# A change to a kernel

A Trainium2 kernel in Tile. Each change is traced through the code before it is run; then its result is given, and at the end why.

## The inputs

From the reference program:

~~~python
D_MODEL = 2048
BATCH = 1
SEQ = 512
DEPTH = 2
D_MIX = D_MODEL
W_GROUP = D_MIX // 4
ROPE_THETA = 500000.0
NORM_EPS = 1e-6
Q_BLOCK = 128
MLA_HEADS = 4
MLA_NOPE = 128
MLA_ROPE = 64
MLA_V = W_GROUP // MLA_HEADS
MLA_Q_LORA = 512
MLA_KV_LORA = 256
S5_GROUP = 16
S5_GROUPS = W_GROUP // S5_GROUP
S5_STATE = 64
S5_DT_MIN = 0.001
S5_DT_MAX = 0.1
RWKV_HEAD = 64
RWKV_HEADS = W_GROUP // RWKV_HEAD
RWKV_DECAY_LORA = 64
RWKV_ICL_LORA = 64
RWKV_GN_EPS = 64e-5
DIFF_HEADS = 4
DIFF_QK = W_GROUP // (2 * DIFF_HEADS)
DIFF_V = 2 * DIFF_QK
DIFF_ROT = DIFF_QK // 4
DIFF_SUBLN_EPS = 1e-5
N_RWKV = 3 * W_GROUP + RWKV_DECAY_LORA + RWKV_ICL_LORA
PROJ_SIZES = (MLA_Q_LORA, MLA_KV_LORA, MLA_ROPE,
              W_GROUP,
              N_RWKV,
              W_GROUP, W_GROUP, W_GROUP,
              D_MIX)
RWKV_SIZES = (W_GROUP, W_GROUP, W_GROUP, RWKV_DECAY_LORA, RWKV_ICL_LORA)
N_IN = sum(PROJ_SIZES)
kernel_name = 'hymba_style_mla_s5_rwkv7_diffattn'
~~~

The reference program's inputs, by name, type and shape:

~~~text
x: float32 [1, 512, 2048]
positions: int32 [1, 512]
norm_g: float32 [2, 2048]
w_in: float32 [2, 2048, 6592]
w_out: float32 [2, 2048, 2048]
mla_q_norm_g: float32 [2, 512]
mla_kv_norm_g: float32 [2, 256]
mla_w_uq: float32 [2, 512, 768]
mla_w_ukv: float32 [2, 256, 1024]
s5_a_re: float32 [2, 32, 64]
s5_a_im: float32 [2, 32, 64]
s5_log_dt: float32 [2, 32]
s5_b_re: float32 [2, 32, 64, 16]
s5_b_im: float32 [2, 32, 64, 16]
s5_c_re: float32 [2, 32, 16, 64]
s5_c_im: float32 [2, 32, 16, 64]
s5_d: float32 [2, 512]
s5_w_glu: float32 [2, 512, 512]
s5_b_glu: float32 [2, 512]
rwkv_mu: float32 [2, 1664]
rwkv_w0: float32 [2, 512]
rwkv_w2: float32 [2, 64, 512]
rwkv_a0: float32 [2, 512]
rwkv_a2: float32 [2, 64, 512]
rwkv_k_k: float32 [2, 512]
rwkv_k_a: float32 [2, 512]
rwkv_r_k: float32 [2, 8, 64]
rwkv_ln_g: float32 [2, 512]
rwkv_ln_b: float32 [2, 512]
diff_lq1: float32 [2, 64]
diff_lk1: float32 [2, 64]
diff_lq2: float32 [2, 64]
diff_lk2: float32 [2, 64]
diff_subln_g: float32 [2, 128]
final_norm_g: float32 [2048]
~~~

## The kernel

This version passes the check below. Parts that the changes do not touch are left out, as marked.

~~~python
import math
from contextlib import ExitStack
import numpy as np
import concourse.bass as bass
import concourse.tile as tile
from concourse import mybir
from concourse._compat import with_exitstack
F32 = mybir.dt.float32
F32R = mybir.dt.float32r
I32 = mybir.dt.int32
AF = mybir.ActivationFunctionType
ALU = mybir.AluOpType
AX = mybir.AxisListType
PSUM = bass.MemoryType.PSUM
DRAM = bass.MemoryType.DRAM
S = 512
DEPTH = 2
EPS = 1e-6
THETA = 500000.0
KAPPA = 0.5 * math.exp(-0.5)
MAGIC = 12582912.0
TWO_PI = 2.0 * math.pi
ORDER = (
    [("lo", 0)]
    + [(n, p) for p in range(2) for n in "rkv"]
    + [("u", t) for t in range(4)]
    + [(n, p) for p in range(2, 4) for n in "rkv"]
    + [("ckv", 0), ("ckv", 1), ("kr", 0)]
    + [("cq", t) for t in range(4)]
    + [("qd", t) for t in range(4)]
    + [("kd", t) for t in range(4)]
    + [("vd", t) for t in range(4)]
    + [("gate", t) for t in (4, 5, 6, 7, 8, 9, 0, 1, 2, 3, 10, 11, 12, 13, 14, 15)]
)
NMT = len(ORDER)
PASS = 1 / 2400.0
# ... lines 37 to 42 stand in the diff
        "qd": 3008, "kd": 3520, "vd": 4032, "gate": 4544}
_c = 0
CC = {}
for _n, _w in (("ident", 128), ("bones", 128), ("maskS", 128), ("neg", 128), ("reset", 512),
               ("qidx", 64), ("bo2", 2), ("one", 2), ("invm", 1), ("invd", 1), ("ssin", 1),
               ("sg", 1), ("mhalf", 32), ("e", 32)):
    CC[_n] = (_c, _w)
    _c += _w
NCC = _c
PV = {}
_c = 0
for _n, _w in (("norm_g", 16), ("mu", 13), ("w0", 4), ("a0", 4), ("k_k", 4), ("k_a", 4),
               ("r_k", 4), ("ln_g", 4), ("ln_b", 4), ("d", 4), ("b_glu", 4), ("qg", 4),
               ("kvg", 2), ("subg", 1), ("lam", 256)):
    PV[_n] = (_c, _w)
    _c += _w
NPV = _c
ST = {}
_c = 0
for _n, _w in (("pr", 36), ("pi", 36), ("m8", 4), ("b1", 64), ("b2", 64), ("c1", 64), ("c2", 64)):
    ST[_n] = (_c, _w)
    _c += _w
NST = _c
def consts():
    c = np.zeros((128, NCC), np.float32)
    def put(n, a):
        o, w = CC[n]
        c[:, o:o + w] = a
    p = np.arange(128)
    put("ident", np.eye(128))
    put("bones", (p[:, None] // 64 == p[None, :] // 64))
    s, t = p[:, None] % 64, p[None, :] % 64
    put("maskS", np.where(p[None, :] < 64, s < t, s <= t))
    put("neg", np.where(p[None, :] > p[:, None], -1e30, 0.0))
    put("reset", np.broadcast_to((np.arange(512) % 64 != 0), (128, 512)))
    put("qidx", np.broadcast_to(np.arange(64), (128, 64)))
    put("bo2", (p[:, None] // 64 == np.arange(2)[None, :]))
    put("one", 1.0)
    inv_m = THETA ** (-np.arange(0, 64, 2) / 64)
    inv_d = THETA ** (-np.arange(0, 16, 2) / 16)
    put("invm", inv_m[p % 32][:, None])
    put("invd", inv_d[p % 8][:, None])
    put("ssin", np.where(p % 64 < 32, -1.0, 1.0)[:, None])
    put("sg", np.where(p < 64, -1.0, 1.0)[:, None])
    put("mhalf", -0.5)
    put("e", np.float32(math.e))
    return c
class Clock:
    def __init__(self, nc):
        self.nc, self.t, self.tasks, self.done = nc, 0.0, [], set()
    def matmul(self, out, lhsT, rhs, **kw):
        self.t += rhs.free_size() * PASS * (1 if rhs.dtype == F32R else 4)
        return self.nc.tensor.matmul(out, lhsT=lhsT, rhs=rhs, **kw)
    def transpose(self, out, in_, identity):
        self.t += out.free_size() * PASS * 2
        return self.nc.tensor.transpose(out, in_, identity)
    def spawn(self, gen, prio):
        self.tasks.append([self.t, prio, len(self.tasks), gen])
        self.tasks.sort(key=lambda x: x[1])
# ... lines 102 to 125 left out
        while not all(k in self.done for k in keys):
            yield 2.0
    def par(self, gens, width):
        gens, on = iter(gens), []
        while True:
            while len(on) < width:
                g = next(gens, None)
                if g is None:
                    break
                on.append([self.t, g])
            if not on:
                return
            x = min(on, key=lambda x: x[0])
            if x[0] > self.t:
                yield x[0] - self.t
                continue
            try:
                x[0] = self.t + next(x[1])
            except StopIteration:
                on.remove(x)
@with_exitstack
def trunk(ctx, tc, io, KT=16, depth=DEPTH):
    nc = tc.nc
    V, A, G, SP = nc.vector, nc.scalar, nc.gpsimd, nc.sync
    PE = Clock(nc)
# ... lines 151 to 157 left out
    ring = ctx.enter_context(pool("ring"))
    zp = ctx.enter_context(pool("zp"))
# ... lines 160 to 167 left out
    def C(n, a=0, b=None):
        o, w = CC[n]
        return cc[:, o + a:o + (w if b is None else b)]
    ident, bones, maskS = C("ident"), C("bones"), C("maskS")
# ... lines 172 to 178 left out
    s5tab = dram("s5tab", [depth, 4, 128, 2, 512])
    s5sm = dram("s5sm", [depth, 4, 128, 2 * NST])
    def weights(pl, src, n, bufs, first=0, into=None):
        w = WCOL
        with tc.high_priority(offset=first) if first else ExitStack():
            raw = pl.tile([128, w], F32, tag="raw", name="raw", bufs=bufs[0])
            SP.dma_start(out=raw[:, :n], in_=src)
            wh, wl = into or (pl.tile([128, w], F32R, tag=t, name=t, bufs=bufs[1]) for t in ("wh", "wl"))
            A.copy(out=wh[:, :n], in_=raw[:, :n])
            V.tensor_sub(out=wl[:, :n], in0=raw[:, :n], in1=wh[:, :n])
        return wh, wl
    def three(ps, ah, al, bh, bl, first, last):
        PE.matmul(ps, lhsT=al, rhs=bh, start=first, stop=False)
        PE.matmul(ps, lhsT=ah, rhs=bl, start=False, stop=False)
        PE.matmul(ps, lhsT=ah, rhs=bh, start=False, stop=last)
    def big(srcs, nk, rh, rl, pss, pl=ring, bufs=(3, 3), before=None):
        for k0 in range(0, nk, 4):
            n = min(4, nk - k0)
            for src, ps in zip(srcs, pss):
                wh, wl = weights(pl, src[:, k0 * 128:(k0 + n) * 128], n * 128, bufs, 1 if before else AHEAD)
# ... lines 199 to 205 left out
    def small(pl, src, nk, rh, rl, ps, bufs=(1, 2)):
        wh, wl = weights(pl, src, nk * 128, bufs)
# ... lines 208 to 213 left out
        V.tensor_scalar(out=k, in0=ang, scalar1=1.0 / TWO_PI, scalar2=MAGIC, op0=ALU.mult, op1=ALU.add)
        V.tensor_scalar(out=k, in0=k, scalar1=MAGIC, scalar2=None, op0=ALU.subtract)
# ... lines 216 to 220 left out
        V.tensor_scalar(out=ang, in0=ang, scalar1=3.1415925, scalar2=-3.1415925, op0=ALU.min, op1=ALU.max)
    def sincos(r, s, c, scale=1.0):
        A.activation(out=s, in_=r, func=AF.Sin, scale=scale)
        A.activation(out=c, in_=r, func=AF.Sin, scale=0.5 * scale)
        A.activation(out=c, in_=c, func=AF.Square)
        V.tensor_scalar(out=c, in0=c, scalar1=-2.0, scalar2=1.0, op0=ALU.mult, op1=ALU.add)
    def rope_tables(pl):
        posi = pl.tile([128, S], I32, name="posi")
        SP.dma_start(out=posi, in_=io["positions"].partition_broadcast(128))
        posf = pl.tile([128, S], F32, name="posf")
        V.tensor_copy(out=posf, in_=posi)
        for n, (inv, j) in enumerate((("invm", 0), ("invd", 2))):
            yield 4.0
            ang = pl.tile([128, S], F32, name="ang", tag="ang")
            V.tensor_scalar(out=ang, in0=posf, scalar1=C(inv), scalar2=None, op0=ALU.mult)
# ... lines 236 to 239 left out
            if n == 0:
                V.tensor_scalar(out=s, in0=s, scalar1=C("ssin"), scalar2=None, op0=ALU.mult)
# ... lines 242 to 250 left out
    def s5_tables(pl, l):
        def t32(n):
            return pl.tile([128, 32], F32, name="s" + n, tag="s" + n)
        par = pl.tile([128, 96], F32, name="s5par", tag="s5par")
        SP.dma_start(out=par, in_=io["s5p"][l])
        lr, li, ldt = par[:, 0:32], par[:, 32:64], par[:, 64:96]
        V.tensor_scalar(out=lr, in0=lr, scalar1=-1e-4, scalar2=None, op0=ALU.min)
        dt, mag, th, tmp, t2 = (t32(n) for n in ("dt", "mag", "th", "tmp", "t2"))
        delta = (1.0 - math.log(float(np.float32(math.e))))
        def exp_(out, x):
            G.tensor_tensor(out=out, in0=C("e"), in1=x, op=ALU.pow)
# ... lines 262 to 264 left out
        V.tensor_tensor(out=tmp, in0=dt, in1=lr, op=ALU.mult)
        exp_(mag, tmp)
        yield 4.0
        V.tensor_tensor(out=th, in0=dt, in1=li, op=ALU.mult)
# ... lines 269 to 276 left out
        V.tensor_tensor(out=pr[:, 1], in0=mag, in1=cs, op=ALU.mult)
        V.tensor_tensor(out=pi[:, 1], in0=mag, in1=sn, op=ALU.mult)
# ... lines 279 to 284 left out
        V.tensor_tensor(out=m8, in0=mag, in1=mag, op=ALU.mult)
        V.tensor_tensor(out=m8, in0=m8, in1=m8, op=ALU.mult)
        V.tensor_tensor(out=m8, in0=m8, in1=m8, op=ALU.mult)
        yield 4.0
        den, nr, fr, fi = t32("den"), t32("nr"), t32("fr"), t32("fi")
        V.tensor_tensor(out=den, in0=lr, in1=lr, op=ALU.mult)
        V.tensor_tensor(out=tmp, in0=li, in1=li, op=ALU.mult)
        V.tensor_tensor(out=den, in0=den, in1=tmp, op=ALU.add)
        V.reciprocal(out=den, in_=den)
        V.tensor_scalar(out=nr, in0=pr[:, 1], scalar1=1.0, scalar2=None, op0=ALU.subtract)
        V.tensor_tensor(out=fr, in0=nr, in1=lr, op=ALU.mult)
        V.tensor_tensor(out=tmp, in0=pi[:, 1], in1=li, op=ALU.mult)
        V.tensor_tensor(out=fr, in0=fr, in1=tmp, op=ALU.add)
        V.tensor_tensor(out=fr, in0=fr, in1=den, op=ALU.mult)
        V.tensor_tensor(out=fi, in0=pi[:, 1], in1=lr, op=ALU.mult)
        V.tensor_tensor(out=tmp, in0=nr, in1=li, op=ALU.mult)
        V.tensor_tensor(out=fi, in0=fi, in1=tmp, op=ALU.subtract)
        V.tensor_tensor(out=fi, in0=fi, in1=den, op=ALU.mult)
        V.tensor_scalar(out=fi, in0=fi, scalar1=C("sg"), scalar2=None, op0=ALU.mult)
        yield 4.0
        thi, tlo = t32("thi"), t32("tlo")
        V.tensor_scalar(out=thi, in0=th, scalar1=8.0 / TWO_PI, scalar2=None, op0=ALU.mult)
        V.tensor_scalar(out=tmp, in0=thi, scalar1=MAGIC, scalar2=MAGIC, op0=ALU.add, op1=ALU.subtract)
        V.tensor_tensor(out=tlo, in0=thi, in1=tmp, op=ALU.subtract)
        mg = MAGIC / 2 ** 17
        V.tensor_scalar(out=thi, in0=tlo, scalar1=mg, scalar2=mg, op0=ALU.add, op1=ALU.subtract)
        V.tensor_tensor(out=tlo, in0=tlo, in1=thi, op=ALU.subtract)
        for q in range(4):
            g0 = 8 * q
            yield 4.0
            sm = pl.tile([128, 2, NST], F32, name="ssm", tag="ssm", bufs=2)
# ... lines 316 to 318 left out
            def smv(n):
                o, w = ST[n]
                return sm[:, :, o:o + w]
# ... lines 322 to 338 left out
            SP.dma_start(out=s5sm[l, q], in_=sm.rearrange("p h n -> p (h n)"))
            yield 4.0
            qb = C("qidx").unsqueeze(1).to_broadcast([128, 8, 64])
# ... lines 342 to 345 left out
            G.tensor_tensor(out=tq, in0=qb, in1=hb, op=ALU.mult)
            V.tensor_scalar(out=tr, in0=tq, scalar1=MAGIC, scalar2=MAGIC, op0=ALU.add, op1=ALU.subtract)
            G.tensor_tensor(out=tq, in0=tq, in1=tr, op=ALU.subtract)
            G.tensor_tensor(out=tr, in0=qb, in1=lb, op=ALU.mult)
# ... lines 350 to 353 left out
            sincos(tq, cs2[:, 1], cs2[:, 0], scale=6.2831850)
            V.tensor_scalar(out=cs2[:, 1], in0=cs2[:, 1], scalar1=C("sg"), scalar2=-1.0,
                            op0=ALU.mult, op1=ALU.mult)
            SP.dma_start(out=s5tab[l, q], in_=cs2.rearrange("p a g q -> p a (g q)"))
    def absorb(sp, k, x, pvt, sqs):
        g = pvt[:, PV["norm_g"][0] + k:PV["norm_g"][0] + k + 1]
        with tc.high_priority(offset=AHEAD):
            A.activation(out=XH[:, k], in_=x, func=AF.Copy, scale=g)
# ... lines 362 to 365 left out
        A.activation(out=sq, in_=src, func=AF.Square)
        if not first:
            G.tensor_tensor(out=sqs, in0=sqs, in1=sq, op=ALU.add)
    def colsum(sqs):
        ps = pb()
        for t in range(4):
            PE.matmul(ps[:, 2 * t:2 * t + 2], lhsT=sqs[:, t * 128:(t + 1) * 128], rhs=C("one"),
# ... lines 373 to 375 left out
        ps = pb()
# ... lines 377 to 379 left out
        A.copy(out=r, in_=ps)
        return r
    def norm_col(lp, sqs, n, eps, name, res):
        ms = lp.tile([128, 4], F32, name=name + "m", tag=name + "m")
        V.tensor_scalar(out=ms, in0=colsum(sqs), scalar1=1.0 / n, scalar2=eps, op0=ALU.mult, op1=ALU.add)
        col = lp.tile([128, 4], F32, name=name + "c", tag=name + "c")
        G.tensor_tensor(out=col, in0=ms, in1=C("mhalf", 0, 4), op=ALU.pow)
        yield 2.0
        res += [col, rows_of(lp, col, name + "r")]
    def z_tile(ps, mu, rxr, out):
        zr = zp.tile([128, S + 1], F32, name="zr", tag="zr", bufs=1)
        G.memset(zr[:, 0:1], 0.0)
        with tc.high_priority(offset=AHEAD):
# ... lines 393 to 395 left out
        V.scalar_tensor_tensor(out=out, in0=d, scalar=mu, in1=zr[:, 1:], op0=ALU.mult, op1=ALU.add)
    def rwkv_two(rp, P, l, d, lo_, z, yD):
# ... lines 398 to 406 left out
        for s in range(2):
# ... lines 408 to 416 left out
            A.activation(out=sq, in_=k, func=AF.Square, scale=P("k_k", p))
            cs = tmp()
            A.activation(out=cs, in_=psw, func=AF.Tanh, scale=0.5, bias=P("w0h", p))
            V.tensor_scalar(out=cs, in0=cs, scalar1=-KAPPA, scalar2=-KAPPA, op0=ALU.mult, op1=ALU.add)
            cum = tmp()
            V.tensor_tensor_scan(out=cum, data0=C("reset"), data1=cs, initial=0.0, op0=ALU.mult, op1=ALU.add)
            E = rp.tile([128, 8, 65], F32, name="E", tag="E")
            G.memset(E[:, :, 0:1], 1.0)
            A.activation(out=E[:, :, 1:65], in_=c3(cum), func=AF.Exp)
            Ei = tmp()
            A.activation(out=Ei, in_=cum, func=AF.Exp, scale=-1.0)
            a = tmp()
            A.activation(out=a, in_=psa, func=AF.Tanh, scale=0.5, bias=P("a0h", p))
# ... lines 430 to 432 left out
            for t in range(4):
                PE.matmul(pn[:, 2 * t:2 * t + 2], lhsT=sq[:, t * 128:(t + 1) * 128], rhs=C("bo2"),
# ... lines 435 to 446 left out
            G.tensor_tensor(out=rn, in0=nm, in1=C("mhalf", 0, 8), op=ALU.pow)
# ... lines 448 to 503 left out
        X = rp.tile([64, 32, 32], F32, name="X", tag="rk")
        for s in range(2):
            for h in range(2):
                SP.dma_start(out=X[32 * s + 16 * h:32 * s + 16 * h + 16],
                             in_=nDs[s][32 * h:32 * h + 32, :, 32 * h:32 * h + 32].rearrange("s y t -> y s t"))
        for j in range(30, 0, -1):
            n = 31 - j
            t2 = X2[:, 0:j * n].rearrange("p (s t) -> p s t", t=n)
            V.tensor_tensor(out=t2, in0=X[:, 0:j, j:j + 1].to_broadcast([64, j, n]),
                            in1=X[:, j:j + 1, j + 1:32].to_broadcast([64, j, n]), op=ALU.mult)
            V.tensor_tensor(out=X[:, 0:j, j + 1:32], in0=X[:, 0:j, j + 1:32], in1=t2, op=ALU.add)
        V.memset(X.rearrange("p s t -> p (s t)")[:, 0:1024:33], 1.0)
        zD = dram(f"zD{l}{d}", [64, 32, 32])
        SP.dma_start(out=zD, in_=X)
# ... lines 518 to 547 left out
        for c in range(8):
# ... lines 549 to 556 left out
            with tc.high_priority(offset=AHEAD):
# ... lines 558 to 573 left out
            for s in range(2):
                T = TS[s]
                with tc.high_priority(offset=AHEAD):
# ... lines 577 to 587 left out
            with tc.high_priority(offset=AHEAD):
# ... lines 589 to 604 left out
        V.tensor_reduce(out=m, in_=O16, axis=AX.X, op=ALU.add)
        V.tensor_scalar(out=m, in0=m, scalar1=-1.0 / 64, scalar2=None, op0=ALU.mult)
        V.tensor_tensor(out=O16, in0=O16, in1=m.unsqueeze(2).to_broadcast([128, 16, 64]), op=ALU.add)
        vr = rp.tile([128, 16], F32, name="vr", tag="vr")
        for j in range(2):
            sq = tmp()
            A.activation(out=sq, in_=O[:, 4 * j:4 * j + 4].rearrange("p c h v -> p (c h v)"), func=AF.Square)
            V.tensor_reduce(out=vr[:, 8 * j:8 * j + 8], in_=sq.rearrange("p (a v) -> p a v", v=64), axis=AX.X,
                            op=ALU.add)
        V.tensor_scalar(out=vr, in0=vr, scalar1=1.0 / 64, scalar2=64e-5, op0=ALU.mult, op1=ALU.add)
        rs = rp.tile([128, 16], F32, name="rs", tag="rs")
        G.tensor_tensor(out=rs, in0=vr, in1=C("mhalf", 0, 16), op=ALU.pow)
        V.tensor_tensor(out=O16, in0=O16, in1=rs.unsqueeze(2).to_broadcast([128, 16, 64]), op=ALU.mult)
# ... lines 618 to 628 left out
    def staged(ps, dst, rxr=None, phase=False):
        t = zp.tile([128, S], F32, name="stg", tag="stg", bufs=2)
        with tc.high_priority(offset=AHEAD):
# ... lines 632 to 638 left out
        SP.dma_start(out=dst, in_=t.rearrange("p (i q) -> p i q", i=8) if phase else t)
    def phases(d):
        return d.rearrange("(i c) (g q) -> (c g) i q", i=8, g=8)
    def s5_unit(sp, l, e, uD, ysD):
        t, hf = e // 2, e % 2
        def t2(n, bufs=2):
            return sp.tile([128, 4, 64], F32, name=n, tag=n, bufs=bufs)
        def t3(n, j, bufs=2):
            return sp.tile([128, 4, j, 16], F32, name=n, tag=n, bufs=bufs)
        sm = sp.tile([128, NST], F32, name="sm", tag="sm", bufs=2)
        SP.dma_start(out=sm, in_=s5sm[l, t, :, hf * NST:(hf + 1) * NST])
        tab = sp.tile([128, 2, 4, 64], F32, name="tab", tag="tab", bufs=2)
        SP.dma_start(out=tab.rearrange("p a g q -> p a (g q)"), in_=s5tab[l, t, :, :, 256 * hf:256 * hf + 256])
        U8 = t2("U8")
        gq = slice(256 * hf, 256 * hf + 256)
        SP.dma_start(out=U8.rearrange("p g q -> p (g q)"), in_=uD[t, :, gq])
        def smv(n):
            o, w = ST[n]
            return sm[:, o:o + w]
# ... lines 658 to 663 left out
        G.tensor_scalar(out=prs, in0=pr, scalar1=C("sg"), scalar2=-1.0, op0=ALU.mult, op1=ALU.mult)
# ... lines 665 to 668 left out
        V.tensor_tensor(out=CA, in0=bj(prs), in1=bc(c1, 9), op=ALU.mult)
        V.tensor_tensor(out=W, in0=bj(pi), in1=bc(c2, 9), op=ALU.mult)
        V.tensor_tensor(out=CA, in0=CA, in1=W, op=ALU.subtract)
        AB, W = t3("AB", 8), t3("W", 9)
        prs = sp.tile([128, 4, 9], F32, name="prs2", tag="prs", bufs=4)
        for i in range(8):
            G.tensor_copy(out=prs[:, :, i], in_=pr[:, :, 7 - i])
            G.tensor_scalar(out=pis[:, :, i], in0=pi[:, :, 7 - i], scalar1=C("sg"), scalar2=None, op0=ALU.mult)
        V.tensor_tensor(out=AB, in0=bj(prs[:, :, 0:8]), in1=bc(b1, 8), op=ALU.mult)
        V.tensor_tensor(out=W[:, :, 0:8], in0=bj(pis[:, :, 0:8]), in1=bc(b2, 8), op=ALU.mult)
        V.tensor_tensor(out=AB, in0=AB, in1=W[:, :, 0:8], op=ALU.add)
        IN = sp.tile([128, 4, 128], F32, name="IN", tag="IN", bufs=1)
        yield 10.0
        ps = pb()
        for g in range(4):
            PE.transpose(ps[:, g * 128:(g + 1) * 128], AB[:, g].rearrange("p i c -> p (i c)"), ident)
        A.copy(out=IN.rearrange("p g x -> p (g x)"), in_=ps)
        K = sp.tile([16, 4, 128], F32, name="K", tag="W", bufs=2)
        ps = pb()
# ... lines 688 to 690 left out
        A.copy(out=K.rearrange("p g x -> p (g x)"), in_=ps[0:16])
# ... lines 692 to 701 left out
        A.copy(out=swf[0:64], in_=psI[64:128, 0:256])
        A.copy(out=swf[64:128], in_=psI[0:64, 0:256])
        v = t2("v")
        V.tensor_tensor(out=v, in0=psI[:, 0:256].rearrange("p (g q) -> p g q", q=64), in1=tab[:, 0], op=ALU.mult)
        G.tensor_tensor(out=sw, in0=sw, in1=tab[:, 1], op=ALU.mult)
        V.tensor_tensor(out=v, in0=v, in1=sw, op=ALU.add)
        m8 = t2("m8", 1)
        V.tensor_copy(out=m8, in_=smv("m8").unsqueeze(2).to_broadcast([128, 4, 64]))
        V.memset(m8[:, :, 0:1], 0.0)
        gs = t2("gs")
        V.tensor_tensor_scan(out=gs.rearrange("p g q -> p (g q)"), data0=m8.rearrange("p g q -> p (g q)"),
                             data1=v.rearrange("p g q -> p (g q)"), initial=0.0, op0=ALU.mult, op1=ALU.add)
        sw2 = t2("sw")
        A.copy(out=sw2[0:64], in_=gs[64:128])
        A.copy(out=sw2[64:128], in_=gs[0:64])
        G.tensor_tensor(out=sw2, in0=sw2, in1=tab[:, 1], op=ALU.mult)
        v2 = t2("v")
        V.tensor_tensor(out=v2, in0=gs, in1=tab[:, 0], op=ALU.mult)
        H = sp.tile([128, 4, 65], F32, name="H", tag="H", bufs=2)
        G.memset(H[:, :, 0:1], 0.0)
        V.tensor_tensor(out=H[:, :, 1:65], in0=v2, in1=sw2, op=ALU.subtract)
        yield 13.0
        psY = pb()
        for g in range(4):
            PE.matmul(psY[:, 64 * g:64 * g + 64], lhsT=T[:, g], rhs=U8[:, g], start=True, stop=False)
            PE.matmul(psY[:, 64 * g:64 * g + 64], lhsT=CA[:, g, 1:9].rearrange("p j c -> p (j c)"),
                      rhs=H[:, g, 0:64], start=False, stop=True)
        ys = t2("gs")
        A.copy(out=ys.rearrange("p g q -> p (g q)"), in_=psY[:, 0:256])
        SP.dma_start(out=ysD[t, :, gq], in_=ys.rearrange("p g q -> p (g q)"))
    def s5_glu(gp, l, P, uD, ysD, out):
        ggD = dram(f"ggD{l}", [4, 128, S])
        GH = gp.tile([128, 4, S], F32R, name="GH", tag="GH")
        GL = gp.tile([128, 4, S], F32R, name="GL", tag="GL")
        def tmp():
            return gp.tile([128, S], F32, name="gt", tag="gt", bufs=3)
        for t in range(4):
            u, y = tmp(), tmp()
            for x, d in ((u, uD), (y, ysD)):
                SP.dma_start(out=x.rearrange("p (i q) -> p i q", i=8), in_=phases(d[t]))
            V.scalar_tensor_tensor(out=y, in0=u, scalar=P("d", t), in1=y, op0=ALU.mult, op1=ALU.add)
            A.activation(out=u, in_=y, func=AF.Square)
            V.tensor_scalar(out=u, in0=u, scalar1=0.044715, scalar2=1.0, op0=ALU.mult, op1=ALU.add)
            V.tensor_tensor(out=u, in0=u, in1=y, op=ALU.mult)
            A.activation(out=u, in_=u, func=AF.Tanh, scale=math.sqrt(2.0 / math.pi))
            V.scalar_tensor_tensor(out=y, in0=u, scalar=1.0, in1=y, op0=ALU.add, op1=ALU.mult)
            A.mul(out=GH[:, t], in_=y, mul=0.5)
            V.scalar_tensor_tensor(out=GL[:, t], in0=y, scalar=0.5, in1=GH[:, t],
                                   op0=ALU.mult, op1=ALU.subtract)
            SP.dma_start(out=ggD[t], in_=y)
        yield 34.0
        for t in range(4):
            ps = pb()
            yield from small(gp, io["w_glu"][l, t], 4, GH, GL, ps)
            th, g = tmp(), tmp()
            SP.dma_start(out=g, in_=ggD[t])
            A.activation(out=th, in_=ps, func=AF.Tanh, scale=0.5, bias=P("bgh", t))
            G.tensor_scalar(out=th, in0=th, scalar1=0.25, scalar2=0.25, op0=ALU.mult, op1=ALU.add)
            o = tmp()
            V.tensor_tensor(out=o.rearrange("p (q i) -> p i q", i=8),
                            in0=th.rearrange("p (i q) -> p i q", i=8),
                            in1=g.rearrange("p (i q) -> p i q", i=8), op=ALU.mult)
# ... lines 764 to 777 stand in the diff
        n = (qb + 1) * 128
        ps = pb()
        for kb in range(qb + 1):
            PE.transpose(ps[:, kb * 128:(kb + 1) * 128], pt[:, kb * 128:(kb + 1) * 128], ident)
        PT = pl.tile([128, n], F32, name="PT", tag=f"PT{qb}", bufs=1)
        A.copy(out=PT, in_=ps[:, 0:n])
        return PT
    def low_rank_col(pl, sqs, n, rxc, name, mul):
        r2 = pl.tile([128, 4], F32, name=name + "2", tag=name + "2")
        V.tensor_tensor(out=r2, in0=rxc, in1=rxc, op=ALU.mult)
        yield 16.0
        ms = pl.tile([128, 4], F32, name=name + "m", tag=name + "m")
        V.tensor_tensor(out=ms, in0=colsum(sqs), in1=r2, op=ALU.mult)
        V.tensor_scalar(out=ms, in0=ms, scalar1=1.0 / n, scalar2=EPS, op0=ALU.mult, op1=ALU.add)
        col = cp.tile([128, 4], F32, name=name + "c", tag=name + "c")
        G.tensor_tensor(out=col, in0=ms, in1=C("mhalf", 0, 4), op=ALU.pow)
        V.tensor_tensor(out=col, in0=col, in1=rxc, op=ALU.mult)
        if mul != 1.0:
            V.tensor_scalar(out=col, in0=col, scalar1=mul, scalar2=None, op0=ALU.mult)
        return col
    def load_split(pl, src, n, P, g, name):
        xh = pl.tile([128, n, S], F32R, name=name + "h")
        xl = pl.tile([128, n, S], F32R, name=name + "l")
        sqs = pl.tile([128, S], F32, name="sqs", tag="sqs")
        for t in range(n):
            r = pl.tile([128, S], F32, name="rw", tag="at", bufs=3)
            SP.dma_start(out=r, in_=src[t])
            A.activation(out=xh[:, t], in_=r, func=AF.Copy, scale=P(g, t))
            V.scalar_tensor_tensor(out=xl[:, t], in0=r, scalar=P(g, t), in1=xh[:, t],
                                   op0=ALU.mult, op1=ALU.subtract)
            if t == 0:
                A.activation(out=sqs, in_=r, func=AF.Square)
            else:
                A.activation(out=r, in_=r, func=AF.Square)
                G.tensor_tensor(out=sqs, in0=sqs, in1=r, op=ALU.add)
        return xh, xl, sqs
    def mla_kv(pa, l, P, aD, rxc, knD, vtD):
        def at():
            return pa.tile([128, S], F32, name="at", tag="at", bufs=3)
        kh, kl, ksq = load_split(pa, aD[0:2], 2, P, "kvg", "ck")
        kvc = yield from low_rank_col(pa, ksq, 256, rxc, "kv", 1.0)
        yield 2.5
        kvr = rows_of(pa, kvc, "kvr")
        for h in range(4):
            ps = pb()
            yield from small(pa, io["w_uk"][l, h], 2, kh, kl, ps)
            t = at()
            V.tensor_tensor(out=t, in0=ps, in1=kvr, op=ALU.mult)
            SP.dma_start(out=knD[h], in_=t)
        ws = [weights(pa, io["w_uv"][l, :, k * 512:k * 512 + 512], 512, (1, 2)) for k in range(2)]
        for t in range(4):
            ps = pb()
            ts_ = slice(t * 128, t * 128 + 128)
            yield 2.0
            for k in range(2):
# ... lines 833 to 837 left out
        qh, ql, sqs = load_split(pa, aD[3:7], 4, P, "qg", "cq")
        qc = yield from low_rank_col(pa, sqs, 512, rxc, "qf", 192.0 ** -0.5)
        qn = cp.tile([128, 4], F32, name="qn", tag="qn")
        V.tensor_scalar(out=qn, in0=qc, scalar1=-1.0, scalar2=None, op0=ALU.mult)
        for j in (4, 5, 0, 1, 2, 3):
            ps = pb()
            yield from small(pa, io["w_uq"][l, j], 4, qh, ql, ps)
            o = pa.tile([128, S], F32, name="qo", tag="at", bufs=3)
            A.copy(out=o, in_=ps)
            SP.dma_start(out=qnD[j] if j < 4 else qrD[j - 4], in_=o)
        return qc, qn
    def mla_rope(pl, aD, qrD, kpD):
        def t2(n):
            return pl.tile([128, S], F32, name=n, tag=n)
        cosT, sinT = t2("cosT"), t2("sinT")
        SP.dma_start(out=cosT, in_=ropeD[0])
        SP.dma_start(out=sinT, in_=ropeD[1])
        kn, ks = t2("kn"), t2("ks")
        for h in range(2):
            SP.dma_start(out=kn[64 * h:64 * h + 64], in_=aD[2, 0:64])
            SP.dma_start(out=ks[64 * h:64 * h + 64], in_=aD[2, 64:128])
        G.tensor_tensor(out=kn, in0=kn, in1=cosT, op=ALU.mult)
        V.tensor_tensor(out=ks, in0=ks, in1=sinT, op=ALU.mult)
        V.tensor_tensor(out=kn, in0=kn, in1=ks, op=ALU.add)
        SP.dma_start(out=kpD, in_=kn)
        for j in range(2):
            q, qs = t2(f"q{j}"), t2(f"qs{j}")
            SP.dma_start(out=q, in_=qrD[j])
            for a in range(4):
                SP.dma_start(out=qs[32 * a:32 * a + 32], in_=qrD[j, 32 * (a ^ 1):32 * (a ^ 1) + 32])
            G.tensor_tensor(out=q, in0=q, in1=cosT, op=ALU.mult)
            V.tensor_tensor(out=qs, in0=qs, in1=sinT, op=ALU.mult)
            V.tensor_tensor(out=q, in0=q, in1=qs, op=ALU.add)
            SP.dma_start(out=qrD[j], in_=q)
        yield 24.0
    def mla_att(pd, qc, qn, qnD, qrD, knD, kpD, vtD, out):
        def raw(src):
            t = pd.tile([128, S], F32, name="raw", tag="raw", bufs=2)
            SP.dma_start(out=t, in_=src)
            return t
        def split(n, t):
            h, l = (pd.tile([128, S], F32R, name=n + x, tag=n + x, bufs=1) for x in "hl")
            A.copy(out=h, in_=t)
            V.tensor_sub(out=l, in0=t, in1=h)
            return h, l
        PH, PL = split("kp", raw(kpD))
        hd = {}
        def head(h):
            Q, K = split("qn", raw(qnD[h])), split("kn", raw(knD[h]))
            VT = pd.tile([128, 4, 128], F32, name="VT", tag="VT", bufs=2)
            SP.dma_start(out=VT, in_=vtD[:, :, 128 * h:128 * h + 128].rearrange("t p f -> p t f"))
            rs, xs = (slice(64 * x, 64 * x + 64) for x in (h % 2, 1 - h % 2))
            r = raw(qrD[h // 2])
            R = pd.tile([128, S], F32R, name="QR", tag="QR", bufs=1)
# ... lines 892 to 904 stand in the diff
            qs = slice(qb * 128, n)
            ps = pb()
            three(ps[:, 0:n], Q[0][:, qs], Q[1][:, qs], K[0][:, 0:n], K[1][:, 0:n], True, False)
            PE.matmul(ps[:, 0:n], lhsT=R[rs, qs], rhs=PL[rs, 0:n], start=False, stop=False)
# ... lines 909 to 917 stand in the diff
                          start=(kb == 0), stop=(kb == qb))
            A.copy(out=o[:, qs], in_=po[:, 0:128])
# ... lines 920 to 926 stand in the diff
        SP.dma_start(out=cosT, in_=ropeD[2])
        SP.dma_start(out=sinT, in_=ropeD[3])
        R = []
        def maps(j):
            return qkD.rearrange("(m r) t -> m r t", r=64)[:, 8 * j:8 * j + 8]
        for j in range(2):
            r = dp.tile([128, S], F32, name=f"R{j}", tag=f"R{j}")
            SP.dma_start(out=r, in_=maps(j))
            R.append(r)
        t = [dp.tile([128, S], F32, name=f"rt{j}", tag=f"rt{j}") for j in range(3)]
        V.tensor_tensor(out=t[0], in0=R[0], in1=cosT, op=ALU.mult)
        G.tensor_tensor(out=t[1], in0=R[1], in1=sinT, op=ALU.mult)
        V.tensor_tensor(out=t[0], in0=t[0], in1=t[1], op=ALU.subtract)
        V.tensor_tensor(out=t[2], in0=R[1], in1=cosT, op=ALU.mult)
        G.tensor_tensor(out=R[1], in0=R[0], in1=sinT, op=ALU.mult)
        V.tensor_tensor(out=t[2], in0=t[2], in1=R[1], op=ALU.add)
        for j, y in ((0, t[0]), (1, t[2])):
            SP.dma_start(out=maps(j), in_=y)
        yield 12.0
    def diff(dp, l, P, pvt, qkD, vD, rxc, out):
        lam_init = 0.8 - 0.6 * math.exp(-0.3 * l)
        o = PV["lam"][0]
        lm = dp.tile([128, 64], F32, name="lm", tag="lm")
        l2 = dp.tile([128, 2], F32, name="l2", tag="l2")
        for j in range(2):
            V.tensor_tensor(out=lm, in0=pvt[:, o + 128 * j:o + 128 * j + 64],
                            in1=pvt[:, o + 128 * j + 64:o + 128 * j + 128], op=ALU.mult)
            V.tensor_reduce(out=l2[:, j:j + 1], in_=lm, axis=AX.X, op=ALU.add)
        A.activation(out=l2, in_=l2, func=AF.Exp)
        nl = dp.tile([128, 1], F32, name="nl", tag="nl")
        V.tensor_tensor(out=nl, in0=l2[:, 1:2], in1=l2[:, 0:1], op=ALU.subtract)
        V.tensor_scalar(out=nl, in0=nl, scalar1=lam_init, scalar2=None, op0=ALU.subtract)
        fc = dp.tile([128, 4], F32, name="fc", tag="fc")
        fn = dp.tile([128, 4], F32, name="fn", tag="fn")
        V.tensor_scalar(out=fc, in0=rxc, scalar1=0.125, scalar2=None, op0=ALU.mult)
        V.tensor_scalar(out=fn, in0=rxc, scalar1=-0.125, scalar2=None, op0=ALU.mult)
        sg = dp.tile([128, 1], F32, name="sgs", tag="sgs")
        V.tensor_scalar(out=sg, in0=P("subg", 0), scalar1=1.0 - lam_init, scalar2=None, op0=ALU.mult)
        hd = {}
# ... lines 966 to 971 stand in the diff
            maps = []
            for m in range(2):
                ms, xs = (slice(64 * x, 64 * x + 64) for x in (m, 1 - m))
                k = raw()
                for x in range(2):
                    SP.dma_start(out=k[64 * x:64 * x + 64], in_=qkD[512 + 128 * h + 64 * m:576 + 128 * h + 64 * m])
                Q, K = (dp.tile([128, S], F32R, name=f"d{n}{m}", tag=f"d{n}{m}", bufs=1) for n in "qk")
                A.copy(out=Q[ms], in_=q[ms])
                V.tensor_sub(out=Q[xs], in0=q[ms], in1=Q[ms])
# ... lines 981 to 1001 stand in the diff
            pr = []
            for m in range(2):
                ms = slice(64 * m, 64 * m + 64)
                ps = pb()
                Q, K = maps[m]
                PE.matmul(ps[:, 0:n], lhsT=Q[ms, qs], rhs=L[ms, 0:n], start=True, stop=False)
                PE.matmul(ps[:, 0:n], lhsT=Q[:, qs], rhs=K[:, 0:n], start=False, stop=True)
                pr.append(softmax(dp, ps, qb, fc, fn, f"dp{m}", 1))
            (p0, r0), (p1, r1) = pr
# ... lines 1011 to 1019 stand in the diff
                PE.matmul(po[:, 0:128], lhsT=PT[:, ks], rhs=VT[:, ks], start=(kb == 0), stop=(kb == qb))
            sq = dp.tile([128, 128], F32, name="dsq", tag="dsq", bufs=2)
            ss = dp.tile([128, 1], F32, name="ss", tag="ss", bufs=4)
            A.activation(out=sq, in_=po[:, 0:128], func=AF.Square, accum_out=ss)
            V.tensor_scalar(out=ss, in0=ss, scalar1=1.0 / 128, scalar2=1e-5, op0=ALU.mult, op1=ALU.add)
            sr = dp.tile([128, 1], F32, name="sr", tag="sr", bufs=4)
            G.tensor_tensor(out=sr, in0=ss, in1=C("mhalf", 0, 1), op=ALU.pow)
            on = dp.tile([128, 128], F32, name="on", tag="on", bufs=2)
            V.tensor_scalar(out=on, in0=po[:, 0:128], scalar1=sr, scalar2=None, op0=ALU.mult)
            yield 5.0
            pf = pb()
            PE.transpose(pf[:, 0:128], on, ident)
            A.mul(out=o[:, qs], in_=pf[:, 0:128], mul=sg)
# ... lines 1033 to 1039 stand in the diff
        return pool(f"{name}{l}", reuse_waits="tile", **kw)
    def vectors(l, eng=SP):
        pvts[l] = cp.tile([128, NPV], F32, name="pvt", tag="pvt")
# ... lines 1043 to 1049 stand in the diff
        with sub("tab", l) as st:
            yield from s5_tables(st, l)
        if l == 0:
            with sub("rope", l) as st:
                yield from rope_tables(st)
        PE.done.add((l, "tab"))
    class Layer:
        def __init__(self, l):
            self.l = l
            self.yD = dram(f"yD{l}", [16, 128, S])
            for n, shape in (("uD", [4, 128, S]), ("ysD", [4, 128, S]), ("qkD", [1024, S]),
                             ("vD", [4, 128, S]), ("aD", [7, 128, S]), ("knD", [4, 128, S]),
                             ("qnD", [4, 128, S]), ("vtD", [4, 128, S]), ("qrD", [2, 128, S]),
                             ("kpD", [128, S]), ("zD", [3, 3, 128, S])):
                setattr(self, n, dram(f"{n}{l}", shape))
            self.MH, self.early = None, []
            self.pvt = pvts[l]
            self.dv = cp.tile([128, 16], F32, name="dv", tag="dv")
            for j, (n, m, a) in enumerate((("w0", 0.5, 0.0), ("a0", 0.5, 0.0), ("k_a", -1.0, 1.0),
                                           ("b_glu", 0.5, 0.0))):
                o = PV[n][0]
                V.tensor_scalar(out=self.dv[:, 4 * j:4 * j + 4], in0=self.pvt[:, o:o + 4], scalar1=m,
                                scalar2=a, op0=ALU.mult, op1=ALU.add)
        def P(self, n, j):
            DV = {"w0h": 0, "a0h": 4, "k_a1": 8, "bgh": 12}
            if n in DV:
                return self.dv[:, DV[n] + j:DV[n] + j + 1]
            return self.pvt[:, PV[n][0] + j:PV[n][0] + j + 1]
        def need(self, *keys):
            yield from PE.need(*[(self.l,) + k for k in keys])
        def finish(self, *key):
            PE.done.add((self.l,) + key)
        def yout(self, j, t):
            SP.dma_start(out=self.yD[j], in_=t)
            self.finish("y", j)
        def ztiles(self, rp, s):
            rk = rp.tile([128, 2, S], F32, name="rk", tag="rk", bufs=1)
            v = rp.tile([128, S + 64], F32, name="zv", tag="zv", bufs=1)
            G.memset(v[:, 0:64] if s == 0 else v[:, S:S + 64], 0.0)
            self.view = [rk[:, 0], rk[:, 1], v[:, 64 * (1 - s):64 * (1 - s) + S]]
            return [rk[:, 0], rk[:, 1], v]
        def z(self, rp, p):
            if p == 0:
                t = self.ztiles(rp, 0)
                yield from self.need(("v", 0))
                yield 16.0 if self.l == 0 else 3.0
                return t
            yield from self.need(("v", p))
            t = self.ztiles(rp, p % 2)
            for j in range(3):
                SP.dma_start(out=self.view[j], in_=self.zD[p - 1, j])
            yield 14.0 if p == 2 else 6.0
            return t
        def recurrent(self):
            for d in range(2):
                with sub(f"rp{d}", self.l, side="right") as rp:
                    yield from rwkv_two(rp, self.P, self.l, d, lambda: (self.lo, self.w2a2),
                                        lambda s: self.z(rp, 2 * d + s), self.yout)
# ... lines 1108 to 1115 stand in the diff
                yield from PE.par((s5_unit(sp, l, e, self.uD, self.ysD) for e in range(8)), 2)
            with sub("glu", l) as gp:
                yield from s5_glu(gp, l, P, self.uD, self.ysD, self.yout)
            yield from self.need(("cq", 3))
            rxc = rx[l][0]
            with sub("mkv", l) as pa:
                yield from mla_kv(pa, l, P, self.aD, rxc, self.knD, self.vtD)
            with sub("mq", l) as pa:
                qc, qn = yield from mla_q(pa, l, P, self.aD, rxc, self.qnD, self.qrD)
            with sub("mr", l) as pa:
                yield from mla_rope(pa, self.aD, self.qrD, self.kpD)
            with sub("ma", l) as pa:
                yield from mla_att(pa, qc, qn, self.qnD, self.qrD, self.knD, self.kpD, self.vtD, self.yout)
            yield from self.need(("vd", 3))
            with sub("dr", l) as pa:
# ... lines 1131 to 1138 stand in the diff
            P = self.P
            if n == "lo":
                self.w2a2 = cp.tile([128, S], F32, name="w2a2", tag="w2a2")
                SP.dma_start(out=self.w2a2, in_=io["w2a2"][self.l])
                self.lo = cp.tile([128, S], F32, name="lo", tag="lo")
                z_tile(ps, P("mu", 0), rxr, self.lo)
                A.activation(out=self.lo[0:64], in_=self.lo[0:64], func=AF.Tanh)
            elif n in "rkv":
                j = "rkv".index(n)
                mu = P("mu", 1 + 3 * t + j)
                if t == 0:
                    z_tile(ps, mu, rxr, self.view[j])
                else:
                    o = zp.tile([128, S], F32, name="stg", tag="stg", bufs=2)
                    z_tile(ps, mu, rxr, o)
                    SP.dma_start(out=self.zD[t - 1, j], in_=o)
            elif n == "u":
                staged(ps, phases(self.uD[t]), rxr, True)
            elif n in ("ckv", "kr", "cq"):
                j = {"ckv": 0, "kr": 2, "cq": 3}[n] + t
                staged(ps, self.aD[j], rxr if n == "kr" else None)
            elif n in ("qd", "kd"):
                j = 128 * t + (512 if n == "kd" else 0)
                staged(ps, self.qkD[j:j + 128], rxr if n == "kd" else None)
            elif n == "vd":
                staged(ps, self.vD[t], rxr)
            else:
                g = zp.tile([128, S], F32, name="stg", tag="stg", bufs=2)
                th = zp.tile([128, S], F32, name="zd", tag="zd", bufs=1)
                y = zp.tile([128, S], F32, name="zr", tag="zr", bufs=1)
                SP.dma_start(out=y, in_=self.yD[t])
                with tc.high_priority(offset=AHEAD):
                    V.tensor_tensor(out=g, in0=ps, in1=rxr, op=ALU.mult)
                A.activation(out=th, in_=g, func=AF.Tanh, scale=0.5)
                G.tensor_scalar(out=th, in0=th, scalar1=0.5, scalar2=0.5, op0=ALU.mult, op1=ALU.add)
                G.tensor_tensor(out=g, in0=g, in1=y, op=ALU.mult)
                G.tensor_tensor(out=g, in0=g, in1=th, op=ALU.mult)
                if self.MH is None:
                    SP.dma_start(out=self.yD[t], in_=g)
                    self.early.append(t)
                else:
                    self.mix(t, g)
            self.finish(n, t)
        def mix(self, t, g):
            A.copy(out=self.MH[:, t], in_=g)
            V.tensor_sub(out=self.ML[:, t], in0=g, in1=self.MH[:, t])
        def in_proj(self, mctx, begun):
            l, pend = self.l, []
            for i, (n, t) in enumerate(ORDER):
                if n == "gate":
                    while (l, "y", t) not in PE.done:
                        yield False
                    if self.MH is None and (l, "rwkv") in PE.done:
                        mp = mctx.enter_context(sub("mix", l, side="right"))
                        self.MH = mp.tile([128, 16, S], F32R, name="MH")
# ... lines 1194 to 1210 left out
        def out_proj(self, wp):
# ... lines 1212 to 1214 left out
            if l == depth - 1:
# ... lines 1216 to 1226 left out
            PE.spawn(norm_task(l + 1, sqs), -1)
        def last_proj(self, wp, src, sqs):
# ... lines 1229 to 1232 left out
            def finish(m, ts, ps, xo, sq=None):
# ... lines 1234 to 1239 left out
                A.activation(out=Fo[:, m, ts], in_=xo[:, :n], func=AF.Copy, scale=fg[:, m:m + 1])
# ... lines 1241 to 1244 left out
            def scale(ts, sq):
                yield 4.0
                ps = pb()
                for t in range(H // 128):
                    tt = slice(t * 128, t * 128 + 128)
                    PE.matmul(ps[:, 2 * t:2 * t + 2], lhsT=sqs[:, ts][:, tt], rhs=C("one"), start=True, stop=False)
                    PE.matmul(ps[:, 2 * t:2 * t + 2], lhsT=sq[:, tt], rhs=C("one"), start=False, stop=True)
# ... lines 1252 to 1254 left out
                G.tensor_tensor(out=ms, in0=ms, in1=C("mhalf", 0, H // 64), op=ALU.pow)
# ... lines 1256 to 1272 left out
            for h in range(2):
                ts = slice(h * H, h * H + H)
                sq = zp.tile([128, S], F32, name="stg", tag="stg", bufs=2)[:, :H]
                for m in range(NK, KT):
                    xo = residual(m, ts)
                    ps = acc()
                    for j in range(4):
                        u = 4 * (m - NK) + j
                        if h == 0:
                            weights(ring, io["w_out"][l, m, :, j * 512:j * 512 + 512], 512, (3, 3), AHEAD,
# ... lines 1283 to 1290 left out
                if h == 0:
                    PE.spawn(scale(ts, sq), -1)
            while PE.tasks:
                yield False
            for _ in scale(ts, sq):
                pass
    def everything():
# ... lines 1298 to 1300 left out
        with pool("start", reuse_waits="tile") as st:
# ... lines 1302 to 1318 left out
            tc.cur_priority += 2 * AHEAD
# ... lines 1320 to 1322 left out
        PE.spawn(first(), -1)
        for l in range(depth):
            L = Layer(l)
            PE.spawn(L.recurrent(), 0)
            PE.spawn(L.others(), 1)
# ... lines 1328 to 1337 left out
def layout(KT=16, **a):
# ... lines 1339 to 1363 left out
    def blocks(w, nk, cols):
        nb = len(cols) // 128
        w = w[:, :, cols].reshape(L, nk, 128, nb, 128)
        return np.ascontiguousarray(w.transpose(0, 3, 2, 1, 4)).reshape(L, nb, 128, nk * 128)
# ... lines 1368 to 1375 left out
    o["w2a2"] = np.ascontiguousarray(np.concatenate([f("rwkv_w2"), f("rwkv_a2")], axis=1))
# ... lines 1377 to 1429 left out
~~~

## The check

Each version is built for the chip and then run in the instruction-level simulator with its race detector on. The run must end, and the outputs must be finite and agree with the reference within bounds. A version can fail by a data race, a semaphore race, a deadlock, NaN or inf, wrong values, a read of memory that it has not written, or a refusal by the build. The simulator fills memory that was never written with NaN and refuses most reads of bytes that still belong to an earlier tile. Tile gives a tile its slot at its first write; tiles of one tag take their slots in the order in which the code first writes them, while other ready work may be reordered; a deadlock over slots is found when the kernel is built.

## Change 1, to the kernel above

~~~diff
--- before.py
+++ after.py
@@ -37,6 +37,7 @@
 HOP = 2.4
 FIRST = 12.0
 WARM = 11
+HEAD, UM, UP, UD = 9.0, 5.5, 1.2, 9.5
 AHEAD = 2000
 WCOL = 512
 COL0 = {"r": 1344, "k": 1856, "v": 2368, "lo": 2880, "u": 832, "ckv": 512, "cq": 0,
@@ -764,14 +765,15 @@
             out(4 + t, o)
     def softmax(pl, ps, qb, fcol, fneg, tag, bufs):
         n = (qb + 1) * 128
-        V.tensor_tensor(out=ps[:, qb * 128:n], in0=ps[:, qb * 128:n], in1=C("neg"), op=ALU.add)
         def small(name):
             return pl.tile([128, 1], F32, name=name, tag="sm1", bufs=16)
         mx, nb, sm, ri = (small(x) for x in ("mx", "nb", "sme", "ri"))
-        V.tensor_reduce(out=mx, in_=ps[:, 0:n], axis=AX.X, op=ALU.max)
-        V.tensor_tensor(out=nb, in0=mx, in1=fneg[:, qb:qb + 1], op=ALU.mult)
         pt = pl.tile([128, n], F32, name="pt", tag=f"{tag}{qb}", bufs=bufs)
-        A.activation(out=pt, in_=ps[:, 0:n], func=AF.Exp, scale=fcol[:, qb:qb + 1], bias=nb, accum_out=sm)
+        with tc.high_priority(offset=AHEAD):
+            V.tensor_tensor(out=ps[:, qb * 128:n], in0=ps[:, qb * 128:n], in1=C("neg"), op=ALU.add)
+            V.tensor_reduce(out=mx, in_=ps[:, 0:n], axis=AX.X, op=ALU.max)
+            V.tensor_tensor(out=nb, in0=mx, in1=fneg[:, qb:qb + 1], op=ALU.mult)
+            A.activation(out=pt, in_=ps[:, 0:n], func=AF.Exp, scale=fcol[:, qb:qb + 1], bias=nb, accum_out=sm)
         V.reciprocal(out=ri, in_=sm)
         return pt, ri
     def transpose_p(pl, pt, qb):
@@ -892,13 +894,15 @@
             A.copy(out=R[rs], in_=r[rs])
             V.tensor_sub(out=R[xs], in0=r[rs], in1=R[rs])
             o = pd.tile([128, S], F32, name="o", tag="o", bufs=1)
+            yield HEAD
             hd[h] = Q, K, R, VT, o, []
         def unit(h, qb):
-            if qb == 0:
-                head(h)
-                yield 11.0
+            if (h, qb) == (0, 0):
+                yield from head(0)
+            if qb == 2 and h < 3:
+                PE.spawn(head(h + 1), 1)
             while h not in hd:
-                yield 1.0
+                yield 0.5
             Q, K, R, VT, o, _ = hd[h]
             rs = slice(64 * (h % 2), 64 * (h % 2) + 64)
             n = (qb + 1) * 128
@@ -909,9 +913,9 @@
             PE.matmul(ps[:, 0:n], lhsT=R[:, qs], rhs=PH[:, 0:n], start=False, stop=True)
             pt, ri = softmax(pd, ps, qb, qc, qn, "pt", 1)
             V.tensor_scalar(out=pt, in0=pt, scalar1=ri, scalar2=None, op0=ALU.mult)
-            yield 7.0 + 0.5 * qb
+            yield UM + 0.5 * qb
             PT = transpose_p(pd, pt, qb)
-            yield 1.8 + 0.1 * qb
+            yield UP + 0.1 * qb
             po = pb()
             for kb in range(qb + 1):
                 PE.matmul(po[:, 0:128], lhsT=VT[:, kb], rhs=PT[:, kb * 128:kb * 128 + 128],
@@ -920,7 +924,7 @@
             hd[h][-1].append(qb)
             if len(hd[h][-1]) == 4:
                 out(h, o)
-        yield from PE.par((unit(h, qb) for h in range(4) for qb in range(4)), 4)
+        yield from PE.par((unit(h, qb) for h in range(4) for qb in range(4)), 3)
     def diff_rope(dp, qkD):
         cosT = dp.tile([128, S], F32, name="dcos", tag="dcos")
         sinT = dp.tile([128, S], F32, name="dsin", tag="dsin")
@@ -966,6 +970,8 @@
         def head(h):
             def raw():
                 return dp.tile([128, S], F32, name="raw", tag="raw", bufs=3)
+            vf = raw()
+            SP.dma_start(out=vf, in_=vD[h])
             q = raw()
             SP.dma_start(out=q, in_=qkD[128 * h:128 * h + 128])
             L = dp.tile([128, S], F32R, name="dkl", tag="dkl", bufs=1)
@@ -981,21 +987,22 @@
                 A.copy(out=K, in_=k)
                 V.tensor_sub(out=L[ms], in0=k[ms], in1=K[ms])
                 maps.append((Q, K))
-            vf = raw()
-            SP.dma_start(out=vf, in_=vD[h])
-            yield 11.0
+            yield 4.0
             pv = pb()
             for j in range(4):
                 PE.transpose(pv[:, j * 128:j * 128 + 128], vf[:, j * 128:j * 128 + 128], ident)
             VT = dp.tile([128, S], F32, name="dVT", tag="dVT", bufs=2)
             A.copy(out=VT, in_=pv)
             o = dp.tile([128, S], F32, name="do", tag="do", bufs=1)
+            yield HEAD - 4.0
             hd[h] = maps, L, VT, o, []
         def unit(h, qb):
-            if qb == 0:
-                yield from head(h)
+            if (h, qb) == (0, 0):
+                yield from head(0)
+            if qb == 2 and h < 3:
+                PE.spawn(head(h + 1), 1)
             while h not in hd:
-                yield 1.0
+                yield 0.5
             maps, L, VT, o, _ = hd[h]
             n = (qb + 1) * 128
             qs = slice(qb * 128, n)
@@ -1011,9 +1018,9 @@
             V.tensor_scalar(out=p0, in0=p0, scalar1=r0, scalar2=None, op0=ALU.mult)
             V.tensor_tensor(out=r1, in0=r1, in1=nl, op=ALU.mult)
             V.scalar_tensor_tensor(out=p0, in0=p1, scalar=r1, in1=p0, op0=ALU.mult, op1=ALU.add)
-            yield 11.0 + 1.0 * qb
+            yield UD + 1.0 * qb
             PT = transpose_p(dp, p0, qb)
-            yield 1.8 + 0.1 * qb
+            yield UP + 0.1 * qb
             po = pb()
             for kb in range(qb + 1):
                 ks = slice(kb * 128, kb * 128 + 128)
@@ -1033,7 +1040,7 @@
             hd[h][-1].append(qb)
             if len(hd[h][-1]) == 4:
                 out(12 + h, o)
-        yield from PE.par((unit(h, qb) for h in range(4) for qb in range(4)), 4)
+        yield from PE.par((unit(h, qb) for h in range(4) for qb in range(4)), 3)
     xD = dram("xD", [depth, 16, 128, S])
     pvts, rx, qcn = {}, {}, {}
     def sub(name, l, **kw):
@@ -1043,7 +1050,7 @@
         eng.dma_start(out=pvts[l], in_=io["pv"][l])
     def norm_task(l, sqs):
         res = []
-        yield 6.0
+        yield 5.0
         yield from norm_col(cp, sqs, KT * 128, EPS, "rx", res)
         rx[l] = res
     def tables(l):
@@ -1108,8 +1115,7 @@
             self.finish("rwkv")
         def others(self):
             l, P = self.l, self.P
-            if l == 0:
-                yield from tables(0)
+            yield from tables(l)
             yield from self.need(("u", 3), ("tab",))
             yield 5.0
             with sub("s5", l) as sp:
@@ -1131,8 +1137,6 @@
                 yield from diff_rope(pa, self.qkD)
             with sub("da", l) as pa:
                 yield from diff(pa, l, P, self.pvt, self.qkD, self.vD, rxc, self.yout)
-            if l + 1 < depth:
-                yield from tables(l + 1)
             self.finish("others")
         def evacuate(self, n, t, ps):
             rxr = rx[self.l][1]
~~~

### Trace

1. Hunks in order.
 - Constants `HEAD, UM, UP, UD`.
 - `softmax`: four instructions move under `tc.high_priority`; touches `ps`, tags `sm1` (16) and `{tag}{qb}`.
 - `mla_att`: `head` becomes a generator, spawned for h+1 at qb 2; tags `raw` (2), `qnh/qnl/knh/knl`, `QR`, `o` (1 each), `VT` (2). Delays change, width 4 to 3.
 - `diff.head`: the `vf` load moves ahead of `q`; tags `raw` (3), `dkl`, `dq*`, `dk*`, `do` (1), `dVT` (2). Same spawn and width change.
 - `norm_task`: delay 6 to 5.
 - `others`: `tables(l)` runs at the start of each layer and no longer at the end of the previous one.

2. Names. The five constants that are used come from one module line: `HEAD, UM, UP, UD = 9.0, 5.5, 1.2, 9.5`. `AHEAD` exists. `PE.spawn` takes a generator and a priority; both heads are generators now, because each holds a `yield`. No stale call `head(h)` without iteration remains: `yield from head(0)` and `PE.spawn(head(h + 1), 1)` are the only two uses in each function.

3. Softmax. Do the moved lines change an operand or a first write? The mask add comes after four `small()` calls, but a `tile()` call takes no slot. First writes remain mx, nb, then `pt` and `sm` in one activation, then `ri`. The operands are the same: VectorE writes fp32 into PSUM, ScalarE reads PSUM and writes SBUF, one PSUM tensor per VectorE instruction. Data edges from the `PE.matmul` writes to the add are traced regardless of priority, so an early priority cannot put the add before `stop=True`. The `sm1` tiles die inside one segment, before any yield: `ri` last serves the scale of `pt`, and r1 last serves the combine. Sixteen slots carry this.

4. `pt{qb}`, `dp0{qb}`, `dp1{qb}` and `PT{qb}` have one buffer. Can unit (h+1,qb) write while (h,qb) still has its transposes to issue? The two are four places apart and `par` holds three, though starts follow list order and ends need not. Suppose (0,0) were live when (1,0) starts: then (0,1), (0,2), (0,3) have started, so at least one has ended, and (0,0) is older and cheaper. By the delays (0,0) ends at 6.7 in mla. (0,3) starts then and (1,0) starts at 7.3. No overlap for the same qb.

5. MLA head prefetch, h = 0. Unit (0,2) begins, spawns head(1), and continues to its own scores. Head(1) then traces `raw(qnD[1])`, the split into `qnh` and `qnl`, and so on. `qnh` has one slot, held by head 0 until the score matmuls of (0,3), which are traced later. Is that a cycle? The write of `qnh`(1) waits for (0,3)'s score matmul. That matmul needs Q(0), K(0), R(0), PH, all written, and a PSUM slot. It takes no tile of tags `raw`, `qn*`, `kn*`, `QR`. The scheduler may pass over the unready copy.

6. The PSUM order is a remaining path for such a cycle: if (1,0)'s `ps`, which needs Q(1), were traced before (0,3)'s `ps`, the tag order would hold (0,3) behind it. `par` appends units in order with `[self.t, g]`, and `min` takes the first among equals. (0,3) is appended no later than (1,0), and its hd entry exists, so it traces its scores on its first turn. The order is (0,3) first, then (1,0). The same holds for heads 2 and 3. Head 3 spawns nothing because of `h < 3`.

7. MLA `raw` with two slots: qn(1) takes one, kn(1) the other, r(1) waits for qn(1)'s readers, which wait for (0,3). All point one way. `VT`(2) needs VT(0)'s slot, whose last reader is the `po` loop of (0,3); head(2) is spawned in (1,2), and that chain also only waits on head 0. `hd[h]` is set after the yield, so no unit sees half a head, and all writes are traced before it. `while h not in hd: yield 0.5` keeps polling.

8. Tag `o`, one slot. (1,0) finds hd at about 9 after the spawn, with (0,3) ending near 15.2 and (1,0) near 15.7. If (1,0)'s `A.copy(out=o...)` came first, it would hold one `po` bank until `out(0, o)`. (0,3) then needs further banks for its transposes and `po`. The bank count of `pb` is in the omitted lines 160 to 167, but one held bank does not close a cycle if the remaining slots cover the tiles that the interleaved work holds together.

9. Diff head. Loads are now vf, q, k0, k1 on three `raw` slots. k1 waits for vf, q or k0. k0's readers write `dk0` and `dkl`, released by (h,3)'s scores. vf's readers are the transposes into `pv`, traced 4.0 later. May `pv` be traced before (h,3)'s `ps`? Yes, (h,2) starts before (h,3). Does `pv` then depend on (h,3)? It needs vf, the first of four in tag order. The q, k0 and k1 of head h are freed by its casts, which depend only on head h-1's scores, all traced earlier, and its vf by its transposes into `pv`. So vf lands and `pv` is written. Had vf stayed fourth, it would have waited on k0, hence on (h,3), with (h,3)'s `ps` behind `pv`; the moved load removes that cycle.

10. `dVT` has two slots: VT(h+1) needs VT(h-1), last read in (h-1,3)'s `po` loop. Numbers: (0,0) lasts 9.5+1.2+5.0 = 15.7, (0,1) 16.8, (0,2) 17.9, (0,3) 19.0. (0,3) starts at 15.7 and traces `po` at 29.7. (1,0) starts at 16.8 and ends at 32.5, where (1,2) starts and spawns head(2). `pv`(2) comes at 36.5, after that `po`. The copy into VT(2) waits on nothing behind it.

11. `do` has one slot: (1,0)'s `A.mul(out=o...)` at 32.5 precedes (0,3)'s at 34.7. Bank `pf`(1,0) stays held until `out(12, o)`. (0,3) still needs its own `pf`; (1,1) ends near 34.7 too, so at most two banks are stuck. (1,2) has yet to pass 9.5+. The rwkv code keeps `pg` and the two `po` together, which suggests at least three slots. `on` is freed by the transpose, not by `A.mul`, so its two slots do not join in. This remains the tightest place, with the count unseen.

12. Pool lifetime: can a spawned head outlive `with sub("ma", l)`? `par` ends only when all sixteen units ended, and (3,x) needs `hd[3]`, set by head 3's last line. No.

13. Tables. `s5_tables(1)` reads `io["s5p"][1]`, `io["s5bc"][1]` and constants only, not `pvts`; its output goes to `s5tab[1]` and `s5sm[1]`. The only printed readers are `s5_unit` of layer 1, after `yield from self.need(("u", 3), ("tab",))` in the same task. `ropeD` is still written in layer 0 through `if l == 0`. With depth 2 both layers get tables. Space: the `tab` pool beside `rp0` is the arrangement layer 0 has, and layer 0's attention pools are closed.

14. `norm_task`: one unit less delay; `rx[l]` is set earlier in the trace, never later, and `colsum` reads `sqs` under tracked dependencies.

15. Weighing. No operand, index or value changes, and no read moves ahead of its writer. The riskiest access is the prefetch of single-buffer Q, K and L while (h,3) has not issued. It is closed by in-order starts in `par` and, in diff, by `vf = raw()` standing first. The remaining doubt is a slot deadlock through `do` with PSUM. The forecast is a pass.

Verdict before the run: it passes the check (chance of passing: 80 in 100).

### Result

The version passed the check.

## Why change 1 passed

A near version deadlocked:

~~~text
DeadlockException: Deadlock detected!
Tile wh_7177 (needed by I-7179, InstTensorCopy from kernel.py::188) is waiting for a slot of tag 'wh' (without tag= or offset=, a tile's tag is its name) of pool 'ring' (bufs=3); all of that tag's slots are held by wh_7020, wh_7141, wh_7159.
Tile raw_7385 (needed by I-7386, InstDMACopy from kernel.py::186) is waiting for a slot of tag 'raw' (without tag= or offset=, a tile's tag is its name) of pool 'ring' (bufs=3); all of that tag's slots are held by raw_7175, raw_7224, raw_7303.
[cut]
~~~

From that version to this one:

~~~diff
--- before.py
+++ after.py
@@ -971,4 +971,6 @@
             def raw():
                 return dp.tile([128, S], F32, name="raw", tag="raw", bufs=3)
+            vf = raw()
+            SP.dma_start(out=vf, in_=vD[h])
             q = raw()
             SP.dma_start(out=q, in_=qkD[128 * h:128 * h + 128])
@@ -986,7 +988,5 @@
                 V.tensor_sub(out=L[ms], in0=k[ms], in1=K[ms])
                 maps.append((Q, K))
-            vf = raw()
-            SP.dma_start(out=vf, in_=vD[h])
-            yield HEAD
+            yield 4.0
             pv = pb()
             for j in range(4):
@@ -995,4 +995,5 @@
             A.copy(out=VT, in_=pv)
             o = dp.tile([128, S], F32, name="do", tag="do", bufs=1)
+            yield HEAD - 4.0
             hd[h] = maps, L, VT, o, []
         def unit(h, qb):
~~~

The break most at hand is a slot cycle in the `diff` head prefetch. `PE.spawn(head(h + 1), 1)` can trace head h+1's transposes into `pv` before (h,3) traces its scores. Tag `raw` has three slots, and `dq0`, `dk0`, `dkl` one each. The casts of q and k0 for head h+1 cannot write until (h,3)'s score matmuls release head h's operands.

In the near version `vf` is the fourth `raw` tile. The q, k0 and k1 of head h+1 hold all three slots until their casts can write, so it waits on (h,3). `pv` waits on `vf`, and (h,3)'s `ps`, a later `pb()` tile, stands behind `pv`: a cycle. Here `vf = raw()` comes first. Its slot comes from head h's tiles, so `pv` fills and is evacuated whatever (h,3) has done; k1 may wait, but no PSUM tile traced before (h,3)'s `ps` needs it.

The printed message names only `wh` and `raw` of pool `ring`, full with three tiles each, and is cut before any attention tile. That is likely the projection stalled as a consequence; how it shares PSUM with `pb` is in omitted lines. The differing lines are only the place of `vf` and the split of `yield HEAD`, which keeps 9.0 in total; moving `pv` earlier cannot itself remove the cycle.

The deciding rule, first writes in tag order, is the check's. The pass settles nothing about the chip.

The trace in hindsight. Step 9 decided it and named the cycle that the near run hit.

Step 2, "The five constants": the line defines four.

Step 5, h = 0, "continues to its own scores": (0,2) spawns head(1) on its first turn, while head(0) is unfinished, then polls `hd`.

Step 8, "(1,0) near 15.7": head(1) is ready about when head(0) is, so (1,0) runs from 7.3 to 14.0, before (0,3)'s 15.2. So in MLA too the first write of head 1's `o` is traced before (0,3) has written and stored head 0's `o`; the case that step 8 put behind an "if" is the one that occurs.

Steps 8 and 11 rested on the unseen bank count, and step 11's "suggests at least three slots" is a guess. The pass settles that doubt for this build, as it does step 13's space argument.

To carry over. When a prefetch is traced ahead of the last users of single-buffer tiles, check that each tile needed to fill a PSUM tile traced before them gets its slot without waiting on those users; its place in a shared tag and that tag's number of slots decide this.
